# A change to a kernel

A Trainium2 kernel in raw Bass. Each change is traced through the code before it is run; then its result is given, and at the end why.

## The inputs

From the reference program:

~~~python
D_MODEL = 1024
BATCH = 1
SEQ = 128
DEPTH = 1
DEC_BATCH = 1
DEC_SEQ = 256
PAST_LEN = 128
GRID_W = 64
POOL_WIDTH = 512
POOL_GROUPS = 4
POOL_GROUP_DIM = POOL_WIDTH // POOL_GROUPS
POOL_WINDOWS = (2, 4, 8, 16)
MLSTM_HEADS = 4
MLSTM_HEAD_DIM = 128
MLSTM_WIDTH = MLSTM_HEADS * MLSTM_HEAD_DIM
MIX_WIDTH = POOL_WIDTH + MLSTM_WIDTH
N_DIR = 2
GATE_COLS = N_DIR * 2 * MLSTM_HEADS
IN_COLS = POOL_WIDTH + 4 * MLSTM_WIDTH + GATE_COLS
CHUNK = 64
N_EXPERTS = 64
TOP_K = 6
N_EXPERT_GROUPS = 8
TOPK_GROUPS = 4
EXPERT_DIM = 256
SHARED_DIM = 256
ROUTED_SCALE = 2.5
N_MOD = 6
EPS = 1e-6
kernel_name = "hybrid_pool_mlstm_moe_flow_step"
_drawn_inputs = setup_inputs
def setup_inputs(seed: int = 0) -> dict:
    key = jax.random.key(seed)
    ks = jax.random.split(key, 26)
    D = D_MODEL
    H, Dh = MLSTM_HEADS, MLSTM_HEAD_DIM
    def nrm(k, shape, s):
        return jax.random.normal(k, shape, jnp.float32) * s
    def gain(k):
        return 1.0 + nrm(k, (DEPTH, D), 0.05)
    b_i = nrm(ks[0], (DEPTH, N_DIR, 1, H), 0.1)
    b_f = 3.0 + 3.0 * jax.random.uniform(ks[1], (DEPTH, N_DIR, 1, H), jnp.float32)
    return {
        "x_prompt": nrm(ks[2], (BATCH, SEQ, D), 1.0),
        "x_sample": nrm(ks[3], (DEC_BATCH, DEC_SEQ, D), 1.0),
        "state_C": nrm(ks[4], (DEC_BATCH, DEPTH, N_DIR, H, Dh, Dh), 0.3),
        "state_n": nrm(ks[5], (DEC_BATCH, DEPTH, N_DIR, H, Dh), 0.3),
        "state_m": nrm(ks[6], (DEC_BATCH, DEPTH, N_DIR, H), 1.0),
        "c": nrm(ks[7], (DEC_BATCH, D), 1.0),
        "c_ctx": nrm(ks[8], (D,), 1.0),
        "w_ada": nrm(ks[9], (DEPTH, D, N_MOD * D), 0.5 * D ** -0.5),
        "b_ada": nrm(ks[10], (DEPTH, N_MOD * D), 0.1),
        "g_pre_mix": gain(ks[11]),
        "w_in": nrm(ks[12], (DEPTH, D, IN_COLS), D ** -0.5),
        "b_gate": jnp.concatenate([b_i, b_f], axis=2),
        "w_pool": nrm(ks[13], (DEPTH, POOL_GROUPS, POOL_GROUP_DIM, POOL_GROUP_DIM), POOL_GROUP_DIM ** -0.5),
        "pool_scale": 1.0 + nrm(ks[14], (DEPTH, POOL_WIDTH), 0.1),
        "w_out": nrm(ks[15], (DEPTH, MIX_WIDTH, D), MIX_WIDTH ** -0.5),
        "g_post_mix": gain(ks[16]),
        "g_pre_ffn": gain(ks[17]),
        "w_router": nrm(ks[18], (DEPTH, D, N_EXPERTS), D ** -0.5),
        "b_router": nrm(ks[19], (DEPTH, N_EXPERTS), 0.01),
        "w_expert_gu": nrm(ks[20], (DEPTH, N_EXPERTS, D, 2 * EXPERT_DIM), D ** -0.5),
        "w_expert_down": nrm(ks[21], (DEPTH, N_EXPERTS, EXPERT_DIM, D), EXPERT_DIM ** -0.5),
        "w_shared_gu": nrm(ks[22], (DEPTH, D, 2 * SHARED_DIM), D ** -0.5),
        "w_shared_down": nrm(ks[23], (DEPTH, SHARED_DIM, D), SHARED_DIM ** -0.5),
        "g_post_ffn": gain(ks[24]),
    }
def setup_inputs(seed=0):
    import zlib
    import numpy as np
    out = dict(_drawn_inputs(seed))
    spreads = {}
    factors = {'g_post_ffn': 4.048}
    for name, (base, spread) in spreads.items():
        noise = np.random.default_rng([zlib.crc32(name.encode()), seed]).standard_normal(out[name].shape)
        drawn = base * np.exp(spread * noise) if base else spread * noise
        out[name] = __import__('jax').numpy.asarray(drawn.astype(out[name].dtype))
    for name, factor in factors.items():
        out[name] = (out[name] * factor).astype(out[name].dtype)
    return out
~~~

## The kernel

This version passes the check below. Parts that the changes do not touch are left out, as marked.

~~~python
from contextlib import ExitStack
import numpy as np
import concourse.bass as bass
from concourse import mybir
P = 128
D = 1024
NC = D // P
T_CTX, T_LAT = 128, 256
T = T_CTX + T_LAT
NT = T // P
GRID_W = 64
WINDOWS = (2, 4, 8, 16)
H = 4
DH = 128
DV = DH + 1
MW = H * DH
NE = 64
NG = 8
TOPK = 6
TOPG = 4
F = 256
CAP = 64
EPS = 1e-6
ROUTED_SCALE = 2.5
# ... lines 25 to 37 stand in the diff
ALU = mybir.AluOpType
ACT = mybir.ActivationFunctionType
AX = mybir.AxisListType
C_IDENT = 0
C_TRI = C_IDENT + P
# ... lines 43 to 51 stand in the diff
    c[:, C_IDENT:C_IDENT + P] = np.eye(P)
    c[:, C_TRI:C_TRI + P] = i[:, None] < i[None, :]
# ... lines 54 to 62 stand in the diff
    for t in range(n):
        lo, hi = max(t - w // 2, 0), min(t + w - w // 2, n)
# ... lines 65 to 73 left out
class Chain:
    def __init__(self, engine, semaphore, count=0):
        self.engine, self.semaphore, self.count = engine, semaphore, count
    def add(self, instruction):
        instruction.then_inc(self.semaphore, 1)
        self.count = self.count + 1
    def wait(self):
        self.engine.wait_ge(self.semaphore, self.count)
    def link(self, instruction):
        self.add(instruction)
        self.wait()
def build_layer(nc, t_in, t_out):
    with ExitStack() as ctx:
        cursor = [(nc.sbuf_base + 31) // 32 * 32]
        def at(name, shape, offset, dt=F32):
            return nc.alloc_sbuf_tensor_at(name, shape, dt, offset=offset)
        def place(name, shape, dt=F32):
            n = int(np.prod(shape[1:])) * 4
            n = (n + 31) // 32 * 32
            o = cursor[0]
            cursor[0] += n
            return nc.alloc_sbuf_tensor_at(name, shape, dt, offset=o)
# ... lines 96 to 99 left out
        def sem(name):
            return ctx.enter_context(nc.semaphore(name))
        w_gu, w_dn, w_lo, tail = [], [], [], []
# ... lines 103 to 108 left out
        tT_lo = at("tT_lo", [P, NC, T], cursor[0], F32R)
        hT_at = cursor[0]
        hT = place("hT", [P, NC, T])
        w_hi = [at(f"w_hi{k}", [P, NC // 2, MW], tail[k], F32R) for k in range(2)]
# ... lines 113 to 132 stand in the diff
        g_in = at("g_in", [36, T], BC)
        g_lf = at("g_lf", [36, T], BC + 1536)
        g_t = at("g_t", [36, T], BC + 3072)
# ... lines 136 to 155 left out
        onehot = [at("onehot0", [P, NT, P], BC + 15360, F32R), at("onehot1", [P, NT, P], BC + 16896, F32R)]
        onehotT = [at("onehotT0", [P, NT, P], BC + 18432, F32R), at("onehotT1", [P, NT, P], Z + 24576, F32R)]
        posm = at("posm", [P, NT, NE], BC + 19968)
# ... lines 159 to 165 stand in the diff
        qT = at("qT", [P, H, T], Z + 12288)
        kT = at("kT", [P, H, T], Z + 18432)
        v1 = at("v1", [P, NT, H, DV], Z + 24576)
# ... lines 169 to 187 left out
        emask = at("emask", [P, NT, NE], R + 3136)
        top2 = at("top2", [P, NT * NG, 8], Z + 24576)
# ... lines 190 to 202 stand in the diff
        rden = small[:, 9:12]
        wsum = small[:, 12:15]
# ... lines 205 to 212 left out
        def bank(b, a=0, z=512):
            return psum[:, 512 * b + a:512 * b + z]
        x_in, ct_in, const_in = sem("x_in"), sem("ct_in"), sem("const_in")
        rows_in, gate_in, pool_in = sem("rows_in"), sem("gate_in"), sem("pool_in")
        state_in, router_in, grow2_in = sem("state_in"), sem("router_in"), sem("grow2_in")
        gu_in = [sem(f"gu_in{s}") for s in range(SLOTS)]
        dn_in = [sem(f"dn_in{s}") for s in range(SLOTS)]
        gu_used = [sem(f"gu_used{s}") for s in range(SLOTS)]
        dn_used = [sem(f"dn_used{s}") for s in range(SLOTS)]
# ... lines 222 to 228 left out
        abs_ready, soft_ready, scans_ready, w_ready, nat_ready = (
            sem("abs_ready"), sem("soft_ready"), sem("scans_ready"), sem("w_ready"), sem("nat_ready"))
        gT_done, gT_ready, em_ready, ktok_done, ktok_ready = (
            sem("gT_done"), sem("gT_ready"), sem("em_ready"), sem("ktok_done"), sem("ktok_ready"))
        w_hi_ready, w_lo_ready, half_used = sem("w_hi_ready"), sem("w_lo_ready"), sem("half_used")
        th_ready, tl_ready, mhi_ready = sem("th_ready"), sem("tl_ready"), sem("mhi_ready")
        dT_done, dT_ready, yp_done, yp_ready = sem("dT_done"), sem("dT_ready"), sem("yp_done"), sem("yp_ready")
        st_done, nm_done, masked, e_ready, p_ready = (
            sem("st_done"), sem("nm_done"), sem("masked"), sem("e_ready"), sem("p_ready"))
        pv_read, state_done = sem("pv_read"), sem("state_done")
        pv_done, nd_ready, unit_ready, kw_ready, c_ready = (
            sem("pv_done"), sem("nd_ready"), sem("unit_ready"), sem("kw_ready"), sem("c_ready"))
        yml_ready, mT_done, mT_ready, mods_out, mods_final = (
            sem("yml_ready"), sem("mT_done"), sem("mT_ready"), sem("mods_out"), sem("mods_final"))
        bc_in = [sem("bc_ctx_in"), sem("bc_lat_in")]
        wo_done, msq, tn_ready, x1_ready, xsq, hp_ready, hi_ready, lo_ready = (
            sem("wo_done"), sem("msq"), sem("tn_ready"), sem("x1_ready"), sem("xsq"), sem("hp_ready"),
            sem("hi_ready"), sem("lo_ready"))
        h2T_done, h2T_ready = sem("h2T_done"), sem("h2T_ready")
# ... lines 248 to 253 stand in the diff
        f_done, f_added = sem("f_done"), sem("f_added")
        oh_ready, gathered, hg_ready, wsl_ready = sem("oh_ready"), sem("gathered"), sem("hg_ready"), sem("wsl_ready")
        hgT_done, hgT_ready, ident_ready = sem("hgT_done"), sem("hgT_ready"), sem("ident_ready")
        ohT_done, ohT_ready, yhi_ready, y_ready = sem("ohT_done"), sem("ohT_ready"), sem("yhi_ready"), sem("y_ready")
        grow2_ready, gate_out, gate_rows_in, total_done, fsq, y_out = (
            sem("grow2_ready"), sem("gate_out"), sem("gate_rows_in"), sem("total_done"),
            sem("fsq"), sem("y_out"))
        mod_dram = nc.dram_tensor("mod_rows", [2, 12, 512], F32).ap()
        def rows_to_dram(engine, m, first, end, semaphore):
            engine.dma_start(mod_dram[m, first:end, :].rearrange("i (j x) -> j i x", j=4), modrow[m:m + 97:32, first:end, :])\
                .then_inc(semaphore, 16)
        def row_from_dram(engine, dst, m, first, semaphore):
# ... lines 266 to 272 left out
        w_egu = t_in["w_expert_gu"][0].rearrange("e (p c) n -> e p c n", c=NC)
        w_edn = t_in["w_expert_down"][0].rearrange("e (p j) n -> e p j n", j=2)
# ... lines 275 to 278 left out
        PRE = len(order) // SLOTS
# ... lines 280 to 290 left out
        def dn_base(s):
            return 1 if s == SLOTS - 1 else 0
# ... lines 293 to 324 left out
        def three(t, out, lhs, rhs, start, stop):
            t.matmul(out, lhs[0], rhs[0], start=start, stop=False)
# ... lines 327 to 333 stand in the diff
            first = T_CTX - 1 if tile == 0 else T - 1 - P * (tile - 1)
            last = first - P
            return slice(first, last if last >= 0 else None, -1)
        def blocks(d):
            return [(0, 0), (1, 1), (1, 2) if d == 0 else (2, 1), (2, 2)]
        def products(t, n):
# ... lines 340 to 353 left out
            for qs in range(NT):
                mine = [b for b in range(4) if bl[b][1] == qs]
                for b in mine:
# ... lines 357 to 362 stand in the diff
            for i in range(NT):
                src = t_in["x_prompt"][0] if i == 0 else t_in["x_sample"][0, P * (i - 1):P * i, :]
                sp.dma_start(x[:, i, :], src).then_inc(x_in, 16)
            for i, name in enumerate(order):
                s = i % SLOTS
                if i >= SLOTS:
                    sp.wait_ge(gu_used[s], i // SLOTS)
                sp.dma_start(w_gu[s][:, :, :], chunk_source(name)).then_inc(gu_in[s], 16)
                if name == "s":
                    wait_chunk(sp, "w1")
                    sp.dma_start(w_dn[s][:, :, :], w_sdn).then_inc(dn_in[s], 16)
            for e in range(SLOTS):
                sp.wait_ge(gu_used[e], PRE)
                sp.dma_start(w_gu[e][:, :, :], w_egu[e]).then_inc(gu_in[e], 16)
# ... lines 377 to 390 stand in the diff
                for half in range(2):
                    s = 2 * q + half
                    e = sp.value_load(table_e[0:1, bass.ds(jj * 4 + (NE + s), 1)], min_val=0, max_val=NE - 1)
                    sp.wait_ge(gu_used[s], jj + (PRE + NE // SLOTS))
                    sp.dma_start(w_gu[s][:, :, :], w_egu[bass.ds(e, 1)].rearrange("e p c n -> p (e c) n"))\
                        .then_inc(gu_in[s], 16)
                    sp.wait_ge(dn_used[s], jj + (NE // SLOTS + dn_base(s)))
                    sp.dma_start(w_dn[s][:, :, :], w_edn[bass.ds(e, 1)].rearrange("e p j n -> p (e j) n"))\
                        .then_inc(dn_in[s], 16)
# ... lines 400 to 413 left out
            for i in range(NT):
                sp.wait_ge(y_out, i + 1)
                dst = t_out[0][0] if i == 0 else t_out[1][0, P * (i - 1):P * i, :]
# ... lines 417 to 420 left out
        def _(a):
# ... lines 422 to 614 left out
            def actT_evac(count):
                a.wait_ge(aT_done, count)
# ... lines 617 to 626 left out
            def hgT_evac(p):
                for n in range(2):
# ... lines 629 to 662 stand in the diff
                a.nop()
# ... lines 664 to 671 left out
        def _(v):
# ... lines 673 to 675 left out
            own.wait()
# ... lines 677 to 765 left out
            def outputs(n):
# ... lines 767 to 779 left out
                for i in range(NT):
                    dst = hsum[:, i, DH * h:DH * (h + 1)]
# ... lines 782 to 798 left out
            def probabilities(n):
# ... lines 800 to 804 left out
                sa, sb = 2 * (h % 2), 2 * (h % 2) + 1
# ... lines 806 to 870 left out
            def sh_a(i):
                v.wait_ge(silu_ready, i + 1)
                if i:
                    v.wait_ge(aT_done, i)
                v.tensor_tensor(act[:, :, :].rearrange("s j q -> s q j"), sil[:, :].rearrange("s (q j) -> s q j", j=2),
                                bank(SH_BANK[i], F, 2 * F).rearrange("s (q j) -> s q j", j=2), ALU.mult)\
                    .then_inc(a_ready, 1)
# ... lines 878 to 919 left out
            def f_first(i):
                if i == 0:
                    v.wait_ge(out_sem, 32)
                for n in range(2):
                    if (i, n) != (NT - 1, 1):
                        v.wait_ge(f_done, 2 * i + n + 1)
                    else:
                        v.wait_ge(dn_used[SLOTS - 1], 1)
                    v.tensor_copy(f_acc[:, i, 512 * n:512 * (n + 1)], bank(5 + n)).then_inc(f_added, 1)
            sh_a(1)
            v.wait_ge(grow2_in, 32)
            v.tensor_tensor(modrow[:, 10:12, :], modrow[:, 10:12, :], grow[:, 0, :, :], ALU.mult).then_inc(grow2_ready, 1)
# ... lines 932 to 936 left out
            own.wait()
            own.link(v.tensor_copy(comb2[:, :, :, 0], comb[:, :, :]))
            own.link(v.tensor_tensor(comb2[:, :, :, 1], comb[:, :, :], comb2[:, :, :, 0].bitcast(F32), ALU.subtract))
            v.wait_ge(pos_done, 1)
# ... lines 941 to 1020 stand in the diff
            def f_add(p):
                for c in range(6):
                    i, n = divmod(c, 2)
                    v.wait_ge(f_done, p * 6 + (5 + c + 1))
# ... lines 1025 to 1049 stand in the diff
                own.link(v.tensor_tensor(hg[:, :, :].rearrange("p n x -> p (n x)"), bank(2 * i, 0, 1024),
                                         gate_rows[:, min(i, 1), :], ALU.mult))
# ... lines 1052 to 1061 left out
        def _(g):
# ... lines 1063 to 1101 left out
        def _(t):
# ... lines 1103 to 1167 left out
            for w in "qkvou":
# ... lines 1169 to 1175 left out
                if w == "v":
                    t.wait_ge(w_ready, 2)
                    t.wait_ge(nat_ready, 9)
                    for a_ in range(3):
                        for tile in range(NT):
                            col = T + 24 * a_ + 8 * tile
# ... lines 1182 to 1217 left out
            def scores(h):
                if h >= 2:
                    t.wait_ge(p_ready, 2 * (h - 1))
                sa, sb = 2 * (h % 2), 2 * (h % 2) + 1
# ... lines 1222 to 1334 left out
            for k in range(NT):
                ins = t.matmul(bank(3, NT * NE, NT * NE + NE), ones, emask[:, k, :], start=(k == 0), stop=(k == 2))
            ins.then_inc(pos_done, 1)
# ... lines 1338 to 1349 stand in the diff
                every = [(i, part) for i in range(NT) for part in (h_hi, h_lo)]
                for k in parts:
                    i, part = every[k]
# ... lines 1353 to 1361 left out
            def combine(p, c, par):
                i, n = divmod(c, 2)
                t.wait_ge(f_added, p * 6 + (c + 5))
                for part in (y_hi, y_lo):
# ... lines 1366 to 1387 stand in the diff
                gather(nxt, 0, (3, 4, 5))
                combine(p, 1, nxt)
                gather(nxt, 1, (0, 1, 2))
                combine(p, 2, nxt)
                gather(nxt, 1, (3, 4, 5))
                combine(p, 3, nxt)
                transposes(p + (NT + 1))
                combine(p, 4, nxt)
                gathered_T(p + 1, 0)
                combine(p, 5, nxt)
# ... lines 1398 to 1412 stand in the diff
            t.wait_ge(oh_ready, 1)
            t.wait_ge(a_ready, 2)
            t.wait_ge(ident_ready, 1)
            onehot_T(0)
            for n in range(2):
# ... lines 1418 to 1442 stand in the diff
                t.nop()
            def total_so_far(c):
# ... lines 1445 to 1452 left out
            def all_outputs(par):
                last_outputs(par, 0)
                total_so_far(3)
                last_outputs(par, 1)
# ... lines 1457 to 1470 stand in the diff
                all_outputs(1)
_INS = ["x_prompt", "x_sample", "state_C", "state_n", "state_m", "c", "c_ctx", "w_ada", "b_ada", "g_pre_mix", "w_in",
# ... lines 1473 to 1475 left out
def kernel(**inputs):
# ... lines 1477 to 1484 left out
    for key, a in arrays.items():
        t_in[key[3:]] = nc.dram_tensor(key, a.shape, mybir.dt.from_np(a.dtype), kind="ExternalInput").ap()
    t_out = [nc.dram_tensor(f"out_{i}", shape, F32, kind="ExternalOutput").ap() for i, shape in enumerate(_OUTS)]
# ... lines 1488 to 1490 left out
~~~

## The check

Each version is built for the chip and then run in the instruction-level simulator with its race detector on. The run must end, and the outputs must be finite and agree with the reference within bounds. A version can fail by a data race, a semaphore race, a deadlock, NaN or inf, wrong values, a read of memory that it has not written, or a refusal by the build. The simulator fills memory that was never written with NaN and refuses most reads of bytes that still belong to an earlier tile.

## Change 1, to the kernel above

~~~diff
--- before.py
+++ after.py
@@ -25,13 +25,53 @@
 NEG = -1e30
 BIG = 1e30
 FAR = 4096.0
-ROUNDS = T // CAP - 1
-N_OVER = (T * TOPK) // (CAP + 1) + 1
-N_OVER += N_OVER % 2
+BLOCK = 32
+SLOTS = 4
+FIXED = 4
+TRIPLES = 6
+SINGLES = 22
+FIRST_SINGLE = NE - SINGLES
+ROUNDS = -(-(T - BLOCK) // CAP)
+N_OVER = (T * TOPK) // (BLOCK + 1) + 1
+N_OVER += -N_OVER % 4
 N_TAB = NE + N_OVER + 2
-MAIN_PAIRS = NE // 2
 OVER_PAIRS = N_OVER // 2
-SLOTS = 4
+LIFT = float(1 << 20)
+def blocks_of(rank):
+    if rank < FIXED:
+        return 2
+    return 3 if rank < FIXED + TRIPLES else 1 if rank >= FIRST_SINGLE else 2
+def plan():
+    three = list(range(FIXED, FIXED + TRIPLES))
+    two = list(range(FIXED + TRIPLES, FIRST_SINGLE))
+    one = list(range(FIRST_SINGLE, NE))
+    wide = (SINGLES - TRIPLES) // 2
+    kinds = [("3+1", TRIPLES), ("2+1+1", wide), ("2+2", (len(two) - wide) // 2)]
+    total = sum(n for _, n in kinds)
+    where = sorted(((k + 0.5) / n, name) for name, n in kinds for k in range(n))
+    groups = [[(r, 2) for r in range(f, f + 2)] for f in range(0, FIXED, 2)]
+    for _, name in where:
+        if name == "3+1":
+            groups.append([(three.pop(0), 3), (one.pop(0), 1)])
+        elif name == "2+2":
+            groups.append([(two.pop(0), 2), (two.pop(0), 2)])
+        else:
+            groups.append([(two.pop(0), 2), (one.pop(0), 1), (one.pop(0), 1)])
+    assert not three and not two and not one and len(groups) == FIXED // 2 + total
+    out = []
+    for g in groups:
+        first, made = 0, []
+        for r, n in g:
+            assert n == blocks_of(r)
+            made.append((r, first, n))
+            first += n
+        assert first == 4
+        out.append(made)
+    return out
+PLAN = plan()
+GROUPS = len(PLAN)
+LOADS = [r for g in PLAN for r, _, _ in g]
+assert GROUPS % 2 == 0 and sorted(LOADS) == list(range(NE)) and LOADS[:FIXED] == list(range(FIXED))
 F32 = mybir.dt.float32
 F32R = mybir.dt.float32r
 I32 = mybir.dt.int32
@@ -43,9 +83,11 @@
 C_ONES = C_TRI + P
 C_MASK = C_ONES + P
 C_IOTA = C_MASK + 2 * P
-C_RANK = C_IOTA + NE
-C_ROUND = C_RANK + 1
-C_END = C_ROUND + ROUNDS
+C_RANK = C_IOTA + P
+C_INDEX = C_RANK + 1
+C_ROUND = C_INDEX + 1
+C_KEY = C_ROUND + ROUNDS
+C_END = C_KEY + NE
 def shape_constants():
     c = np.zeros((P, C_END), np.float32)
     i = np.arange(P)
@@ -54,9 +96,11 @@
     c[:, C_ONES:C_ONES + P] = 1.0
     c[:, C_MASK:C_MASK + P] = np.where(i[:, None] > i[None, :], NEG, 0.0)
     c[:, C_MASK + P:C_MASK + 2 * P] = np.where(i[:, None] < i[None, :], NEG, 0.0)
-    c[:, C_IOTA:C_IOTA + NE] = np.arange(NE)
+    c[:, C_IOTA:C_IOTA + P] = np.arange(P)
     c[:, C_RANK] = i + 1
-    c[:, C_ROUND:C_END] = CAP * np.arange(1, ROUNDS + 1) - FAR
+    c[:, C_INDEX] = i
+    c[:, C_ROUND:C_ROUND + ROUNDS] = CAP * np.arange(ROUNDS) - FAR
+    c[:, C_KEY:C_END] = -np.arange(NE) + LIFT * (np.arange(NE) < FIXED)
     return c
 def box(n, w):
     m = np.zeros((n, n))
@@ -113,20 +157,21 @@
         tT_hi = [at(f"tT_hi{k}", [P, NC // 2, T], tail[2 + k], F32R) for k in range(2)]
         const = place("const", [P, C_END])
         modrow = place("modrow", [P, 12, P])
-        ident_w = at("ident_w", [P, NT, P + 4], cursor[0] + 1024, F32R)
+        ident_w = at("ident_w", [P, NT, P + 8], cursor[0] + 1024, F32R)
         grow = place("grow", [P, 3, 2, P])
         w_router = place("w_router", [P, NC, NE])
         b_router = place("b_router", [P, NE])
         small = place("small", [P, 48])
+        table_e = at("table_e", [1, N_TAB + 2], cursor[0], I32)
         scT = place("scT", [P, NC, 32])
-        table_e = place("table_e", [1, N_TAB + 2], I32)
         BC = region(24576)
         Z = region(49152)
         assert cursor[0] <= nc.sbuf_usable_end, (cursor[0], nc.sbuf_usable_end)
         ident = const[:, C_IDENT:C_IDENT + P]
         tri = const[:, C_TRI:C_TRI + P]
         ones = const[:, C_ONES:C_ONES + P]
-        iota = const[:, C_IOTA:C_IOTA + NE]
+        iota = const[:, C_IOTA:C_IOTA + P]
+        experts = const[:, C_IOTA:C_IOTA + NE]
         def mask(d):
             return const[:, C_MASK + d * P:C_MASK + (d + 1) * P]
         xn = at("xn", [P, NT, D], BC)
@@ -159,7 +204,7 @@
         comb = at("comb", [P, NT, NE], BC + 20736)
         comb2 = at("comb2", [P, NT, NE, 2], BC + 21984, F32R)
         wsl = at("wsl", [P, 2], BC + 21536)
-        rank0 = at("rank0", [P, N_TAB], BC + 21568)
+        rank0 = at("rank0", [P, N_OVER + 2], BC + 21568)
         u_tok = at("u_tok", [P, NT, MW], Z)
         hsum = at("hsum", [P, NT, MW], Z)
         o_tok = at("o_tok", [P, NT, MW], Z + 6144)
@@ -190,13 +235,20 @@
         gext = at("gext", [P, NT, NG + 4], Z + 25344)
         gout = at("gout", [P, NT, NG + 4], Z + 25536)
         best = at("best", [P, NT, 8], Z + 25728)
-        flags = at("flags", [NE, ROUNDS, NE], Z + 26112)
-        index = at("index", [NE, ROUNDS, NE], Z + 27392)
-        match = at("match", [NE, ROUNDS, NE], Z + 28672)
-        match2 = at("match2", [NE, ROUNDS, NE], Z + 29952)
-        items = at("items", [NE, 8], Z + 31232)
-        diag_e = at("diag_e", [NE, NE], Z + 31264)
-        diag_r = at("diag_r", [NE, NE], Z + 31520)
+        flags = at("flags", [P, ROUNDS, NE], Z + 26112)
+        index = at("index", [P, ROUNDS, NE], Z + 27648)
+        match = at("match", [P, ROUNDS, NE], Z + 29184)
+        match2 = at("match2", [P, ROUNDS, NE], Z + 30720)
+        items = at("items", [P, 8], Z + 32256)
+        alloc = at("alloc", [P, NE], Z + 32288)
+        key = at("key", [P, NE], Z + 27648)
+        own_key = at("own_key", [NE, NE], Z + 27904)
+        beaten = at("beaten", [NE, NE], Z + 28160)
+        ranked = at("ranked", [NE, NE], Z + 28416)
+        diag_s = at("diag_s", [NE, NE], Z + 28672)
+        part = at("part", [P, NE], Z + 28928)
+        diag_e = at("diag_e", [P, N_OVER + 2], Z + 26112)
+        diag_r = at("diag_r", [P, N_OVER + 2], Z + 26624)
         sum_sq = small[:, 0:3]
         rstd = small[:, 3:6]
         den = small[:, 6:9]
@@ -248,6 +300,8 @@
         logit_done, prob_ready, emask_ready, pos_done, item_ready, tab_done, tab_ready = (
             sem("logit_done"), sem("prob_ready"), sem("emask_ready"), sem("pos_done"), sem("item_ready"),
             sem("tab_done"), sem("tab_ready"))
+        beaten_ready, rank_done, order_item_ready, order_done, order_ready = (
+            sem("beaten_ready"), sem("rank_done"), sem("order_item_ready"), sem("order_done"), sem("order_ready"))
         sh_gu_done = sem("sh_gu_done")
         silu_ready, a_ready, aT_done, actT_ready = (
             sem("silu_ready"), sem("a_ready"), sem("aT_done"), sem("actT_ready"))
@@ -327,7 +381,7 @@
             t.matmul(out, lhs[0], rhs[1], start=False, stop=False)
             return t.matmul(out, lhs[1], rhs[0], start=False, stop=stop)
         SH_BANK = [0, 2, 4]
-        STEPS = 7
+        STEPS = 8
         def natural(d, tile):
             if d == 0:
                 return slice(P * tile, P * tile + P)
@@ -357,6 +411,9 @@
                     ins = t.matmul(bank(6, DV * qs, DV * (qs + 1)), pt[:, b, :], v1[:, bl[b][0], h, :],
                                    start=(b == mine[0]), stop=(b == mine[-1]))
             ins.then_inc(pv_done, 1)
+        def load_wait(n):
+            return n % SLOTS, PRE + 1 + n // SLOTS
+        first_load = [sum(len(g) for g in PLAN[:k]) for k in range(GROUPS + 1)]
         block = ctx.enter_context(nc.Block())
         @block.sync
         def _(sp):
@@ -377,14 +434,16 @@
                 if dn_base(e):
                     sp.wait_ge(dn_used[e], dn_base(e))
                 sp.dma_start(w_dn[e][:, :, :], w_edn[e]).then_inc(dn_in[e], 16)
-            with sp.Fori(1, NE // SLOTS) as it:
-                for s in range(SLOTS):
-                    sp.wait_ge(gu_used[s], it + PRE)
-                    sp.dma_start(w_gu[s][:, :, :], w_egu[bass.ds(it * SLOTS + s, 1)].rearrange("e p c n -> p (e c) n"))\
-                        .then_inc(gu_in[s], 16)
-                    sp.wait_ge(dn_used[s], it + dn_base(s))
-                    sp.dma_start(w_dn[s][:, :, :], w_edn[bass.ds(it * SLOTS + s, 1)].rearrange("e p j n -> p (e j) n"))\
-                        .then_inc(dn_in[s], 16)
+            sp.wait_ge(order_ready, 1)
+            for n in range(FIXED, NE):
+                s = n % SLOTS
+                e = sp.value_load(table_e[0:1, LOADS[n]:LOADS[n] + 1], min_val=0, max_val=NE - 1)
+                sp.wait_ge(gu_used[s], PRE + n // SLOTS)
+                sp.dma_start(w_gu[s][:, :, :], w_egu[bass.ds(e, 1)].rearrange("e p c n -> p (e c) n"))\
+                    .then_inc(gu_in[s], 16)
+                sp.wait_ge(dn_used[s], n // SLOTS + dn_base(s))
+                sp.dma_start(w_dn[s][:, :, :], w_edn[bass.ds(e, 1)].rearrange("e p j n -> p (e j) n"))\
+                    .then_inc(dn_in[s], 16)
             sp.wait_ge(tab_ready, 1)
             n_pairs = sp.value_load(table_e[0:1, N_TAB:N_TAB + 1], min_val=0, max_val=OVER_PAIRS)
             def over_pair(jj, q):
@@ -629,34 +688,33 @@
                     a.wait_ge(hgT_done, p * 2 + (n + 1))
                     a.activation(hgT[:, 4 * n:4 * n + 4, :].rearrange("p c s -> p (c s)"), bank(n), ACT.Copy)\
                         .then_inc(hgT_ready, 1)
-            def pair(it, q):
-                p = it * 2 + q
-                sb = 2 * q + 1
-                a.wait_ge(gu_used[sb], it + (PRE + 1))
+            def group(p, s_last, loads):
+                a.wait_ge(gu_used[s_last], loads)
                 a.wait_ge(a_ready, p + NT)
                 a.activation(sil[:, :], bank(2, 0, F), ACT.Silu).then_inc(silu_ready, 1)
                 hg_evac(p + 1)
                 actT_evac(p + (NT + 1))
                 hgT_evac(p + 1)
-                a.wait_ge(dn_used[sb], it + (1 + dn_base(sb)))
+                a.wait_ge(dn_used[s_last], loads + (dn_base(s_last) - PRE))
                 a.activation(y_hi[:, :], bank(3, 0, 1024), ACT.Copy).then_inc(yhi_ready, 1)
             hg_evac(0)
             hgT_evac(0)
-            with a.Fori(0, MAIN_PAIRS // 2) as it:
-                for q in range(2):
-                    pair(it, q)
+            for k in range(GROUPS):
+                group(k, *load_wait(first_load[k + 1] - 1))
+            def over(jj, q):
+                group(jj * 2 + (GROUPS + q), 2 * q + 1, jj + (PRE + 1 + NE // SLOTS))
             a.wait_ge(tab_ready, 1)
             n_pairs = a.value_load(table_e[0:1, N_TAB:N_TAB + 1], min_val=0, max_val=OVER_PAIRS)
             with a.If(n_pairs > 0):
-                pair(MAIN_PAIRS // 2, 0)
+                over(0, 0)
             with a.Else():
                 a.nop()
             with a.If(n_pairs > 1):
-                pair(MAIN_PAIRS // 2, 1)
+                over(0, 1)
                 with a.Fori(1, OVER_PAIRS // 2) as jj:
                     for q in range(2):
                         with a.If(jj * 2 + q < n_pairs):
-                            pair(jj + MAIN_PAIRS // 2, q)
+                            over(jj, q)
                         with a.Else():
                             a.nop()
             with a.Else():
@@ -941,80 +999,98 @@
             ranks = bank(3, 0, NT * NE).rearrange("p (i e) -> p i e", i=NT)
             own.link(v.scalar_tensor_tensor(posm[:, :, :], ranks, 1.0, emask[:, :, :], ALU.add, ALU.mult))
             own.link(v.tensor_scalar(posm[:, :, :], posm[:, :, :], -1.0, None, ALU.add))
-            own.add(v.tensor_copy(table_e[0:1, 0:NE], const[0:1, C_IOTA:C_IOTA + NE]))
-            own.add(v.memset(rank0[:, 0:NE], 0.0))
-            own.wait()
-            def make_onehot(p, par):
+            counts = bank(3, NT * NE, NT * NE + NE)
+            own.link(v.scalar_tensor_tensor(key[:, :], counts, float(NE), const[:, C_KEY:C_END], ALU.mult, ALU.add))
+            own.link(v.tensor_tensor(own_key[:, :], key[0:NE, :], ident[0:NE, 0:NE], ALU.mult))
+            own.link(v.tensor_reduce(items[0:NE, 0:1], own_key[:, :], AX.X, ALU.add))
+            v.tensor_scalar(beaten[:, :], key[0:NE, :], items[0:NE, 0:1], None, ALU.is_lt).then_inc(beaten_ready, 1)
+            def slots_of(e, par, column, first, width, after=None):
+                own.add(v.tensor_copy(ident_w[:, :, P + 2 * column:P + 2 * column + 2],
+                                      comb2[:, :, bass.ds(e, 1), :].rearrange("p i o w -> p i (o w)")))
+                for i in range(NT):
+                    dst = onehot[par][:, i, first:first + width]
+                    if after is None:
+                        ins = v.tensor_scalar(dst, iota[:, 0:width], posm[:, i, bass.ds(e, 1)], None, ALU.is_equal)
+                    else:
+                        ins = v.tensor_scalar(dst, iota[:, 0:width], after, posm[:, i, bass.ds(e, 1)], ALU.add, ALU.is_equal)
+                    if i < NT - 1:
+                        own.add(ins)
+                return ins
+            def make_onehot(k):
+                for column, (r, first, n) in enumerate(PLAN[k]):
+                    e = r if r < FIXED else v.value_load(table_e[0:1, r:r + 1], min_val=0, max_val=NE - 1)
+                    ins = slots_of(e, k % 2, column, BLOCK * first, BLOCK * n)
+                    if column < len(PLAN[k]) - 1:
+                        own.add(ins)
+                ins.then_inc(oh_ready, 1)
+            def make_onehot_over(jj, q):
                 for half in range(2):
-                    item = p * 2 + half
-                    e = v.value_load(table_e[0:1, bass.ds(item, 1)], min_val=0, max_val=NE - 1)
-                    own.add(v.tensor_copy(ident_w[:, :, P + 2 * half:P + 2 * half + 2],
-                                          comb2[:, :, bass.ds(e, 1), :].rearrange("p i o w -> p i (o w)")))
-                    for i in range(NT):
-                        ins = v.tensor_scalar(onehot[par][:, i, CAP * half:CAP * (half + 1)], iota,
-                                              rank0[:, bass.ds(item, 1)], posm[:, i, bass.ds(e, 1)], ALU.add, ALU.is_equal)
-                        if (half, i) != (1, NT - 1):
-                            own.add(ins)
+                    item = jj * 4 + (2 * q + half)
+                    e = v.value_load(table_e[0:1, bass.ds(item + NE, 1)], min_val=0, max_val=NE - 1)
+                    ins = slots_of(e, q, half, CAP * half, CAP, rank0[:, bass.ds(item, 1)])
+                    if half == 0:
+                        own.add(ins)
                 ins.then_inc(oh_ready, 1)
-            def onehot_T(p, par):
+            def onehot_T(p, par, parts):
                 v.wait_ge(ohT_done, p + 1)
-                tiles = bank(2, 0, (P + 4) * NT).rearrange("p (i x) -> p i x", i=NT)
+                tiles = bank(2, 0, (P + 8) * NT).rearrange("p (i x) -> p i x", i=NT)
                 v.tensor_copy(onehotT[par][:, :, :], tiles[:, :, 0:P]).then_inc(ohT_ready, 1)
-                for half in range(2):
-                    q = slice(CAP * half, CAP * (half + 1))
-                    v.tensor_reduce(wsl[q, par:par + 1], tiles[q, :, P + 2 * half:P + 2 * half + 2], AX.XY, ALU.add)\
-                        .then_inc(wsl_ready, 1)
-            counts = bank(3, NT * NE, NT * NE + NE)[0:NE, :]
+                for column, (first, end) in enumerate(parts):
+                    q = slice(first, end)
+                    ins = v.tensor_reduce(wsl[q, par:par + 1], tiles[q, :, P + 2 * column:P + 2 * column + 2], AX.XY, ALU.add)
+                    if column < len(parts) - 1:
+                        own.add(ins)
+                ins.then_inc(wsl_ready, 1)
+            def parts_of(k):
+                return [(BLOCK * f, BLOCK * (f + n)) for _, f, n in PLAN[k]]
+            HALVES = [(0, CAP), (CAP, P)]
+            f_first(0)
+            sh_a(2)
+            make_onehot(0)
+            v.wait_ge(rank_done, 1)
+            ranks_of = bank(4, 0, NE)
+            own.link(v.scalar_tensor_tensor(ranked[:, :], ranks_of[0:NE, :], const[0:NE, C_INDEX:C_INDEX + 1],
+                                            experts[0:NE, :], ALU.is_equal, ALU.mult))
+            own.link(v.tensor_reduce(items[0:NE, 1:2], ranked[:, :], AX.X, ALU.add))
+            v.tensor_scalar(diag_s[:, :], ident[0:NE, 0:NE], items[0:NE, 1:2], None, ALU.mult).then_inc(order_item_ready, 1)
+            f_first(1)
+            onehot_T(0, 0, parts_of(0))
+            v.wait_ge(order_done, 1)
+            v.tensor_copy(table_e[0:1, 0:NE], bank(4, NE, 2 * NE)[0:1, :]).then_inc(order_ready, 1)
+            own.link(v.tensor_scalar(alloc[:, :], ranks_of, float(FIRST_SINGLE), -float(BLOCK), ALU.is_ge, ALU.mult))
+            own.link(v.tensor_scalar(part[:, :], ranks_of, float(FIXED + TRIPLES), float(BLOCK), ALU.is_lt, ALU.mult))
+            own.link(v.tensor_tensor(alloc[:, :], alloc[:, :], part[:, :], ALU.add))
+            own.link(v.tensor_scalar(part[:, :], ranks_of, float(FIXED), -float(BLOCK), ALU.is_lt, ALU.mult))
+            own.link(v.scalar_tensor_tensor(alloc[:, :], alloc[:, :], float(CAP), part[:, :], ALU.add, ALU.add))
+            own.link(v.tensor_tensor(part[:, :], counts, alloc[:, :], ALU.subtract))
             for r in range(ROUNDS):
-                own.add(v.tensor_scalar(flags[:, r, :], counts, float(CAP * (r + 1)), None, ALU.is_gt))
+                own.add(v.tensor_scalar(flags[:, r, :], part[:, :], float(CAP * r), None, ALU.is_gt))
             own.wait()
             fl = flags[:, :, :].rearrange("p r e -> p (r e)")
             ix = index[:, :, :].rearrange("p r e -> p (r e)")
             own.link(v.tensor_tensor_scan(ix, fl, fl, 0.0, ALU.add, ALU.bypass))
             mt = match[:, :, :].rearrange("p r e -> p (r e)")
-            own.link(v.scalar_tensor_tensor(mt, ix, const[0:NE, C_RANK:C_RANK + 1], fl, ALU.is_equal, ALU.mult))
-            f_first(0)
-            sh_a(2)
-            make_onehot(0, 0)
-            f_first(1)
-            onehot_T(0, 0)
+            own.link(v.scalar_tensor_tensor(mt, ix, const[:, C_RANK:C_RANK + 1], fl, ALU.is_equal, ALU.mult))
             own.link(v.tensor_tensor(match2[:, :, :], match[:, :, :],
-                                     const[0:NE, C_IOTA:C_IOTA + NE].unsqueeze(1).broadcast_to([NE, ROUNDS, NE]), ALU.mult))
+                                     experts.unsqueeze(1).broadcast_to([P, ROUNDS, NE]), ALU.mult))
             own.link(v.tensor_reduce(items[:, 0:1], match2[:, :, :].rearrange("p r e -> p (r e)"), AX.X, ALU.add))
-            own.link(v.tensor_tensor(match2[:, :, :], match[:, :, :],
-                                     const[0:NE, C_ROUND:C_END].unsqueeze(2).broadcast_to([NE, ROUNDS, NE]), ALU.mult))
+            own.link(v.tensor_tensor(match2[:, :, :], alloc[:, :].unsqueeze(1).broadcast_to([P, ROUNDS, NE]),
+                                     const[:, C_ROUND:C_ROUND + ROUNDS].unsqueeze(2).broadcast_to([P, ROUNDS, NE]), ALU.add))
+            own.link(v.tensor_tensor(match2[:, :, :], match2[:, :, :], match[:, :, :], ALU.mult))
             own.link(v.tensor_reduce(items[:, 1:2], match2[:, :, :].rearrange("p r e -> p (r e)"), AX.X, ALU.add))
             own.link(v.tensor_scalar(items[:, 1:2], items[:, 1:2], FAR, None, ALU.add))
-            own.add(v.tensor_scalar(diag_e[:, :], ident[0:NE, 0:NE], items[:, 0:1], None, ALU.mult))
-            v.tensor_scalar(diag_r[:, :], ident[0:NE, 0:NE], items[:, 1:2], None, ALU.mult).then_inc(item_ready, 1)
-            v.wait_ge(tab_done, 1)
-            own.add(v.tensor_copy(table_e[0:1, NE:N_TAB], bank(4, 0, N_TAB - NE)[0:1, :]))
-            own.add(v.tensor_copy(rank0[:, NE:N_TAB], bank(4, NE, NE + N_TAB - NE)))
-            own.link(v.tensor_scalar(match[0:1, 0, 0:OVER_PAIRS], const[0:1, C_IOTA:C_IOTA + OVER_PAIRS], 2.0,
-                                     index[0:1, ROUNDS - 1, NE - 1:NE], ALU.mult, ALU.is_lt))
-            own.link(v.tensor_reduce(items[0:1, 2:3], match[0:1, 0, 0:OVER_PAIRS], AX.X, ALU.add))
-            by_parity = match[0:1, 0, 0:OVER_PAIRS + OVER_PAIRS % 2].rearrange("p (n two) -> p two n", two=2)
-            own.link(v.tensor_reduce(items[0:1, 3:5], by_parity, AX.X, ALU.add))
-            own.link(v.tensor_tensor(items[0:1, 3:4], items[0:1, 3:4], items[0:1, 4:5], ALU.subtract))
-            own.link(v.tensor_copy(table_e[0:1, N_TAB + 1:N_TAB + 2], items[0:1, 3:4]))
-            v.tensor_copy(table_e[0:1, N_TAB:N_TAB + 1], items[0:1, 2:3]).then_inc(tab_ready, 1)
-            v.wait_ge(tab_ready, 1)
-            own.wait()
+            own.add(v.tensor_scalar(diag_e[:, :], ident[:, 0:N_OVER + 2], items[:, 0:1], None, ALU.mult))
+            v.tensor_scalar(diag_r[:, :], ident[:, 0:N_OVER + 2], items[:, 1:2], None, ALU.mult).then_inc(item_ready, 1)
             f_first(2)
-            count0 = own.count
-            def pair(it, q):
-                p = it * 2 + q
-                own.count = it * (2 * STEPS) + (count0 + q * STEPS)
-                v.wait_ge(ohT_done, p + 1)
-                make_onehot(p + 1, (q + 1) % 2)
+            def group_output(p, par):
                 v.wait_ge(silu_ready, p + (NT + 1))
                 v.wait_ge(aT_done, p + NT)
-                v.wait_ge(wsl_ready, p * 2 + 2)
+                v.wait_ge(wsl_ready, p + 1)
                 v.scalar_tensor_tensor(act[:, :, :].rearrange("s j q -> s q j"), sil[:, :].rearrange("s (q j) -> s q j", j=2),
-                                       wsl[:, q:q + 1], bank(2, F, 2 * F).rearrange("s (q j) -> s q j", j=2),
+                                       wsl[:, par:par + 1], bank(2, F, 2 * F).rearrange("s (q j) -> s q j", j=2),
                                        ALU.mult, ALU.mult).then_inc(a_ready, 1)
                 f_add(p)
-                onehot_T(p + 1, (q + 1) % 2)
+            def low_y(p):
                 v.wait_ge(yhi_ready, p + 1)
                 v.wait_ge(y_ready, p + 1)
                 v.tensor_tensor(y_lo[:, :], bank(3, 0, 1024), y_hi[:, :].bitcast(F32), ALU.subtract).then_inc(y_ready, 1)
@@ -1025,25 +1101,62 @@
                     v.wait_ge(f_added, p * 6 + (c + 1))
                     dst = f_acc[:, i, 512 * n:512 * (n + 1)]
                     v.tensor_tensor(dst, dst, bank(5 + n), ALU.add).then_inc(f_added, 1)
-            with v.Fori(0, MAIN_PAIRS // 2) as it:
-                for q in range(2):
-                    pair(it, q)
+            def over_table():
+                v.wait_ge(tab_done, 1)
+                own.add(v.tensor_copy(table_e[0:1, NE:N_TAB], bank(4, 2 * NE, 2 * NE + N_OVER + 2)[0:1, :]))
+                own.add(v.tensor_copy(rank0[:, :], bank(4, 256, 256 + N_OVER + 2)))
+                own.wait()
+            def over_count():
+                own.link(v.tensor_scalar(match[0:1, 0, 0:OVER_PAIRS], const[0:1, C_IOTA:C_IOTA + OVER_PAIRS], 2.0,
+                                         index[0:1, ROUNDS - 1, NE - 1:NE], ALU.mult, ALU.is_lt))
+                own.link(v.tensor_reduce(items[0:1, 2:3], match[0:1, 0, 0:OVER_PAIRS], AX.X, ALU.add))
+                by_parity = match[0:1, 0, 0:OVER_PAIRS].rearrange("p (n two) -> p two n", two=2)
+                own.link(v.tensor_reduce(items[0:1, 3:5], by_parity, AX.X, ALU.add))
+                own.link(v.tensor_tensor(items[0:1, 3:4], items[0:1, 3:4], items[0:1, 4:5], ALU.subtract))
+                own.link(v.tensor_copy(table_e[0:1, N_TAB + 1:N_TAB + 2], items[0:1, 3:4]))
+                v.tensor_copy(table_e[0:1, N_TAB:N_TAB + 1], items[0:1, 2:3]).then_inc(tab_ready, 1)
+                v.wait_ge(tab_ready, 1)
+            for k in range(GROUPS):
+                v.wait_ge(ohT_done, k + 1)
+                if k + 1 < GROUPS:
+                    make_onehot(k + 1)
+                else:
+                    make_onehot_over(0, 0)
+                if k == 0:
+                    over_table()
+                group_output(k, k % 2)
+                onehot_T(k + 1, (k + 1) % 2, parts_of(k + 1) if k + 1 < GROUPS else HALVES)
+                low_y(k)
+                if k == 0:
+                    over_count()
+            count0 = own.count
+            def over(jj, q):
+                p = jj * 2 + (GROUPS + q)
+                own.count = jj * (2 * STEPS) + (count0 + q * STEPS)
+                v.wait_ge(ohT_done, p + 1)
+                if q == 0:
+                    make_onehot_over(jj, 1)
+                else:
+                    make_onehot_over(jj + 1, 0)
+                group_output(p, q)
+                onehot_T(p + 1, (q + 1) % 2, HALVES)
+                low_y(p)
             n_pairs = v.value_load(table_e[0:1, N_TAB:N_TAB + 1], min_val=0, max_val=OVER_PAIRS)
             with v.If(n_pairs > 0):
-                pair(MAIN_PAIRS // 2, 0)
+                over(0, 0)
             with v.Else():
                 v.nop()
             with v.If(n_pairs > 1):
-                pair(MAIN_PAIRS // 2, 1)
+                over(0, 1)
                 with v.Fori(1, OVER_PAIRS // 2) as jj:
                     for q in range(2):
                         with v.If(jj * 2 + q < n_pairs):
-                            pair(jj + MAIN_PAIRS // 2, q)
+                            over(jj, q)
                         with v.Else():
                             v.nop()
             with v.Else():
                 v.nop()
-            own.count = n_pairs * STEPS + (count0 + STEPS * MAIN_PAIRS)
+            own.count = n_pairs * STEPS + count0
             v.wait_ge(gate_rows_in, 32)
             def gated(i):
                 v.wait_ge(fsq, i + 1)
@@ -1338,12 +1451,17 @@
             t.wait_ge(prob_ready, 1)
             sh_down(0)
             transposes(2)
+            t.wait_ge(beaten_ready, 1)
+            t.wait_ge(a_ready, 3)
+            t.matmul(bank(4, 0, NE), ones[0:NE, :], beaten[:, :], start=True, stop=True).then_inc(rank_done, 1)
             sh_down(1)
             transposes(3)
             sh_down(2)
+            t.wait_ge(order_item_ready, 1)
+            t.matmul(bank(4, NE, 2 * NE), ones[0:NE, :], diag_s[:, :], start=True, stop=True).then_inc(order_done, 1)
             def onehot_T(par):
                 for i in range(NT):
-                    ins = t.matmul(bank(2, (P + 4) * i, (P + 4) * (i + 1)), onehot[par][:, i, :], ident_w[:, i, :],
+                    ins = t.matmul(bank(2, (P + 8) * i, (P + 8) * (i + 1)), onehot[par][:, i, :], ident_w[:, i, :],
                                    start=True, stop=True)
                 ins.then_inc(ohT_done, 1)
             def gather(par, n, parts):
@@ -1366,22 +1484,32 @@
                     ins = t.matmul(bank(5 + n), onehotT[par][:, i, :], part[:, 512 * n:512 * (n + 1)],
                                    start=(part is y_hi), stop=(part is y_lo))
                 ins.then_inc(f_done, 1)
-            def pair(it, q):
-                p = it * 2 + q
-                slots = (2 * q, 2 * q + 1)
+            def tiles_of(group_slots, width):
+                made = []
+                for s, first, end in group_slots:
+                    for col in range(first, end, width):
+                        made.append((s, slice(col, col + width), col + width == end))
+                return made
+            def over_rows():
+                t.wait_ge(item_ready, 1)
+                t.matmul(bank(4, 2 * NE, 2 * NE + N_OVER + 2), ones, diag_e[:, :], start=True, stop=True)
+                t.matmul(bank(4, 256, 256 + N_OVER + 2), ones, diag_r[:, :], start=True, stop=True).then_inc(tab_done, 1)
+            def group(p, par, group_slots, gu_loads, width, after_gu=None):
+                tiles = tiles_of(group_slots, width)
                 t.wait_ge(hgT_ready, p * 2 + 2)
-                t.wait_ge(wsl_ready, p * 2 + 2)
-                for s in slots:
-                    t.wait_ge(gu_in[s], it * 16 + 16 * (PRE + 1))
+                t.wait_ge(wsl_ready, p + 1)
+                for (s, _, _), loads in zip(group_slots, gu_loads):
+                    t.wait_ge(gu_in[s], loads * 16)
                 for c in range(NC):
-                    for half, s in enumerate(slots):
-                        rows = slice(CAP * half, CAP * (half + 1))
+                    for s, rows, last in tiles:
                         ins = t.matmul(bank(2)[rows, :], hgT[:, c, rows], w_gu[s][:, c, :],
-                                       start=(c == 0), stop=(c == NC - 1), tile_position=(0, CAP * half))
-                        if c == NC - 1:
+                                       start=(c == 0), stop=(c == NC - 1), tile_position=(0, rows.start))
+                        if c == NC - 1 and last:
                             ins.then_inc(gu_used[s], 1)
+                if after_gu is not None:
+                    after_gu()
                 t.wait_ge(oh_ready, p + 2)
-                nxt = (q + 1) % 2
+                nxt = (par + 1) % 2
                 t.wait_ge(y_ready, p + 1)
                 gather(nxt, 0, (0, 1, 2))
                 combine(p, 0, nxt)
@@ -1398,15 +1526,14 @@
                 gathered_T(p + 1, 1)
                 onehot_T(nxt)
                 t.wait_ge(actT_ready, p + (NT + 1))
-                for s in slots:
-                    t.wait_ge(dn_in[s], it * 16 + 16 * (1 + dn_base(s)))
+                for (s, _, _), loads in zip(group_slots, gu_loads):
+                    t.wait_ge(dn_in[s], (loads + (dn_base(s) - PRE)) * 16)
                 for n in range(2):
                     for j in range(2):
-                        for half, s in enumerate(slots):
-                            rows = slice(CAP * half, CAP * (half + 1))
+                        for s, rows, last in tiles:
                             ins = t.matmul(bank(3 + n)[rows, :], actT[:, j, rows], w_dn[s][:, j, 512 * n:512 * (n + 1)],
-                                           start=(j == 0), stop=(j == 1), tile_position=(0, CAP * half))
-                            if n == 1 and j == 1:
+                                           start=(j == 0), stop=(j == 1), tile_position=(0, rows.start))
+                            if n == 1 and j == 1 and last:
                                 ins.then_inc(dn_used[s], 1)
             t.wait_ge(hi_ready, NT)
             t.wait_ge(lo_ready, NT)
@@ -1418,25 +1545,27 @@
                 gather(0, n, range(6))
             for n in range(2):
                 gathered_T(0, n)
-            t.wait_ge(item_ready, 1)
-            t.matmul(bank(4, 0, NE), ones[0:NE, :], diag_e[:, :], start=True, stop=True)
-            t.matmul(bank(4, NE, 2 * NE), ones[0:NE, :], diag_r[:, :], start=True, stop=True).then_inc(tab_done, 1)
-            with t.Fori(0, MAIN_PAIRS // 2) as it:
-                for q in range(2):
-                    pair(it, q)
+            for k in range(GROUPS):
+                where = [load_wait(first_load[k] + m) for m in range(len(PLAN[k]))]
+                group_slots = [(s, BLOCK * f, BLOCK * (f + n)) for (s, _), (_, f, n) in zip(where, PLAN[k])]
+                group(k, k % 2, group_slots, [loads for _, loads in where],
+                      2 * BLOCK if all(n == 2 for _, _, n in PLAN[k]) else BLOCK, over_rows if k == 0 else None)
+            def over(jj, q):
+                loads = jj + (PRE + 1 + NE // SLOTS)
+                group(jj * 2 + (GROUPS + q), q, [(2 * q, 0, CAP), (2 * q + 1, CAP, P)], [loads, loads], CAP)
             t.wait_ge(tab_ready, 1)
             n_pairs = t.value_load(table_e[0:1, N_TAB:N_TAB + 1], min_val=0, max_val=OVER_PAIRS)
             odd = t.value_load(table_e[0:1, N_TAB + 1:N_TAB + 2], min_val=0, max_val=1)
             with t.If(n_pairs > 0):
-                pair(MAIN_PAIRS // 2, 0)
+                over(0, 0)
             with t.Else():
                 t.nop()
             with t.If(n_pairs > 1):
-                pair(MAIN_PAIRS // 2, 1)
+                over(0, 1)
                 with t.Fori(1, OVER_PAIRS // 2) as jj:
                     for q in range(2):
                         with t.If(jj * 2 + q < n_pairs):
-                            pair(jj + MAIN_PAIRS // 2, q)
+                            over(jj, q)
                         with t.Else():
                             t.nop()
             with t.Else():
@@ -1457,14 +1586,14 @@
                 total_so_far(4)
                 total_so_far(5)
                 last_outputs(par, 2)
-            t.wait_ge(f_added, n_pairs * 6 + (6 * MAIN_PAIRS + 6))
-            t.wait_ge(hgT_ready, n_pairs * 2 + (2 * MAIN_PAIRS + 2))
+            t.wait_ge(f_added, n_pairs * 6 + (6 * GROUPS + 6))
+            t.wait_ge(hgT_ready, n_pairs * 2 + (2 * GROUPS + 2))
             total_so_far(0)
             total_so_far(1)
-            t.wait_ge(wsl_ready, n_pairs * 2 + (2 * MAIN_PAIRS + 2))
+            t.wait_ge(wsl_ready, n_pairs + (GROUPS + 1))
             total_so_far(2)
-            t.wait_ge(ohT_ready, n_pairs + (MAIN_PAIRS + 1))
-            t.wait_ge(y_ready, n_pairs + (MAIN_PAIRS + 1))
+            t.wait_ge(ohT_ready, n_pairs + (GROUPS + 1))
+            t.wait_ge(y_ready, n_pairs + (GROUPS + 1))
             with t.If(odd > 0):
                 all_outputs(0)
             with t.Else():
~~~

### Trace

1. Hunks in order.
- Constants: `BLOCK`, `PLAN`, `ROUNDS`, `N_OVER`, `N_TAB` change.
- Const columns: `C_IOTA` becomes 128 wide, and `C_INDEX` and `C_KEY` are new.
- SBUF: `ident_w` grows to P+8, `table_e` moves over `scT`, `rank0` shrinks, and the Z scratch is laid out anew.
- Five semaphores are added and `STEPS` becomes 8.
- SP loads experts 4 to 63 through `table_e`.
- ACT: `group` and `over` replace `pair`.
- DVE: ranking in bank 4, then `make_onehot`, overflow table, unrolled groups. `wsl_ready` rises once per group.
- PE: ranking matmuls, `over_rows`, and matmuls on 32-column tiles.

2. Plan. three = ranks 4..9, two = 10..41 (32 of them), one = 42..63 (22). wide = 8, and the kinds give 6 + 8 + 12 = 26 groups. With the two fixed ones, `GROUPS` = 28, even. Singles used: 6 + 16 = 22. Pairs used: 8 + 24 = 32. The assertions hold.

3. Constants. `ROUNDS` = ceil(352/64) = 6. `N_OVER` = 2304//33 + 1 = 70, then +2 = 72. `N_TAB` = 138 and `OVER_PAIRS` = 36. `C_RANK` = 768, `C_INDEX` = 769, `C_ROUND` = 770..775, `C_KEY` = 776..839, `C_END` = 840. Const takes 3360 bytes against 2848 before, while `table_e` gives back 416: net growth 96 bytes. The total depends on hidden lines.

4. Overlaps. `table_e` takes 560 of the 1024 bytes of `scT`. Its first write now follows `order_done`, very late; the `scT` readers are left out. `ident_w` is 3·136·4 = 1632 bytes from offset 1024 of `grow`, ending at 2656 of 3072. `rank0` ends at BC+21568+296 = 21864, below `comb2` at 21984.

5. Z scratch. flags 26112..27648, index ..29184, match ..30720, match2 ..32256, items ..32288, alloc ..32544. key, own_key, beaten, ranked, diag_s and part fill 27648..29184, inside index. Does the scan into `index` overwrite something live? `rank_done` and `order_done` are waited for before it, so PE has finished `beaten` and `diag_s`. `part` is read by the flags, closed by `own.wait()`. diag_e and diag_r lie in flags, whose readers were linked. Whether a hidden tensor lies in 31776..32544 is not printed.

6. Ranking values. Every partition of `counts` holds all counts, since lhsT is `ones`. key = 64·count − e + LIFT for e < 4, an integer below 2^24, so exact. beaten[p,f] = key[f] < key[p]; the column sum is the number of experts that beat f, a strict permutation. Experts 0..3 take ranks 0..3 in some order. Does that break the fixed loads? `e = r if r < FIXED` ignores the table there, and all four get alloc 64. `ranked` reduces to the expert of rank p; `diag_s` spreads it into a row. Correct.

7. Alloc: rank<4: 64−32+32 = 64; 4..9: 96; 10..41: 64; ≥42: 32. These match `blocks_of`. Overflow offset: (alloc + 64r − FAR)·match, plus FAR, gives alloc + 64r when matched and FAR otherwise. The comparison iota + offset == posm is right. Each expert's overflow needs at least 33 tokens for its first item, so at most 69 items for 72 places. Count 384 with alloc 32 needs 6 rounds.

8. Bank 4. `sh_a(2)` reads it; PE waits `a_ready` 3 before `rank_done`'s matmul. The order matmul writes columns 64..128 with start=True; per the Trainium skill's PSUM page this clears bits, not data, so ranks 0..64 survive. Can PE write bank 4 while DVE reads `ranks_of`? The order matmul waits `order_item_ready`, after DVE's first reads. `over_rows` waits `item_ready`, after the last. The down product waits `actT_ready` 4, which follows `over_table` and `a_ready`. The banks that `gather` and `gathered_T` write are left out. If they were 3 or 4, the late reads of `counts` and `ranks_of` would race. `hgT_evac` shows 0 and 1 for the transposes, but `t.wait_ge(y_ready, p + 1)` before `gather` leaves some doubt.

9. Start-up deadlock? DVE: beaten_ready, f_first(0), sh_a(2), make_onehot(0), wait rank_done, order_item_ready, f_first(1), onehot_T(0), wait order_done. PE: sh_down(0), transposes(2), beaten/a_ready 3, rank_done, sh_down(1), transposes(3), sh_down(2), order matmul, then `oh_ready` 1 and onehot_T(0). Each wait has its source earlier on the other engine. SP waits `order_ready` only after the four fixed loads, which group 0 and group 1 need. `over_rows` waits `item_ready`, which DVE reaches without group 0 output. No cycle.

10. Load counts. n=4: slot 0, SP waits gu_used PRE+1 and dn_used 1+base; PE used load 0 at exactly those values. n=63: slot 3, waits PRE+15, PE waits 16·(PRE+16). Overflow jj=0 waits PRE+16 on SP and 16·(PRE+17) on PE. No group has over three loads, so slots differ, and load n−4 always belongs to an earlier group. ACT waits on the last load, and `tiles_of` puts it last.

11. `wsl_ready`: one from each onehot_T, so p+1 at group p. The earlier reduces only add to `own`; VectorE's FIFO puts them before the last one. `STEPS`: 4 + 3 adds in make_onehot_over, 1 in onehot_T = 8. Middle trip k=13 is a plain python count. At k=27 the next is make_onehot_over(0,0), parity 0, equal to 28%2. Last overflow: jj=17 makes item 73 of 74.

12. `table_e` read by DVE in make_onehot(1): the copy incremented `order_ready`, not waited by DVE, but many later `own.link` waits on later DVE instructions come between, so it is complete.

13. 32-column tiles: outputs start at 0, 32, 64, 96 with `tile_position=(0, rows.start)`; has_written clears per quadrant, so each start=True at c=0 is independent. DVE slices (0,96), (96,128), (64,96) start on quadrants.

14. `ident_w` columns P+4..P+7: does PE read them unwritten? In group 0 only P..P+3 are set, and P+6, P+7 are never set by printed lines. The bytes lie in grow[:,1] and grow[:,2], which earlier work loads; the initialising lines are left out. Their products fall in PSUM columns that no reduce reads, because each output column depends on its own moving column alone. Only a never-written partition of `grow` would matter.

15. Unrolled `value_load`: 60 on SP and as many on DVE. The Trainium skill does not say how many registers that takes; a build refusal is possible.

16. Weighing: no printed line gives a fault. The riskiest new accesses are the late reads of banks 3 and 4, closed for the printed writers by `t.wait_ge(item_ready, 1)` and `actT_ready`. Remaining doubts are the hidden gather banks, the stale `ident_w` columns and registers. The forecast is a pass.

Verdict before the run: it passes the check (chance of passing: 69 in 100).

### Result

The version read memory that it had not written, or went out of bounds.

~~~text
RuntimeError: Attempt to read data for sbuf tensor ident_w_70 (id: 27) accessed memory that's potentially conflicting with
  - grow_71 (line 139, 
~~~

## Trying a fix

Step 14 found the columns and dismissed them. The cut message names `ident_w_70` as read and `grow_71` as conflicting: columns P+4 to P+7, added by widening to `P + 8`, still hold `grow` bytes when `onehot_T(0)` reads them. A write of finite values must come first.

~~~diff
--- before.py
+++ after.py
@@ -1047,4 +1047,6 @@
             f_first(0)
             sh_a(2)
+            own.link(v.tensor_copy(ident_w[:, :, P + 4:P + 8],
+                                   comb2[:, :, 0:2, :].rearrange("p i o w -> p i (o w)")))
             make_onehot(0)
             v.wait_ge(rank_done, 1)
~~~

The copy writes all four added columns on every partition before `oh_ready` can reach 1, and no reduce reads their products in group 0. It takes the same form as the copy in `slots_of`, beside bytes that copy already overwrites, so `grow` readers are likely finished. `count0` is taken later and absorbs the extra increment. The run stopped early, so later groups, the overflow path and the late bank 4 reads remain untested. Chance of passing: 77 in 100.

The patched version passed the check.

The run confirms that four finite columns written before `oh_ready` cure the refusal, and the later groups and late bank 4 reads passed as far as this input exercises them. That `grow`'s readers are finished was a guess at left-out lines; the race detector raised nothing. The change is kept whole, at the price of one extra copy and its wait. The patched version was not run on a chip.

## Why change 1 failed

The stated check refuses most reads of bytes that still belong to an earlier tile, whether or not the results are used. Before the change each `ident_w` tile had P+4 columns, and the two halves of `make_onehot` wrote the last four, so the full-width read named none left over. By the code, a chip would not be harmed (not run): a moving column affects only its own output column, and no reduce reads the output of a column that its group has not filled. So the patch changes no result that is used. It only gives the discarded columns written bytes, which satisfies the check.

The trace in hindsight. Step 14 closed the fault wrongly with "Only a never-written partition of `grow` would matter". That treats loaded `grow` bytes as a valid source for a read through `ident_w`. The argument about unread PSUM columns is sound for the values but does not answer the check's rule. Step 4 had computed the overlap, "ending at 2656 of 3072", and drew nothing from it. Step 16 is therefore false where it says "no printed line gives a fault". Step 12 also misplaces the first read of `table_e` on DVE: `PLAN[1]` holds ranks 2 and 3, below `FIXED`, so `make_onehot(1)` loads nothing and the first read is in `make_onehot(2)`; this has no part in the failure.

The printed code was enough: `enumerate(PLAN[k])` gives columns 0 and 1 for `PLAN[0]`, against a read of all P+8 columns. By the plan's ordering, the first three-owner group is k = 3. The register doubt of step 15 is answered by the patched version, which keeps the same `value_load` calls and passes.

To carry over. When a change widens a buffer that is laid over another tensor and fills it by a varying count, compare the columns written before the first read with the columns that read names, even where the extra results are discarded.
